# A change to a kernel

A Trainium2 kernel in raw Bass. Each change is traced through the code before it is run; then its result is given, and at the end why.

## The inputs

From the reference program:

~~~python
D_MODEL = 1024
BATCH = 1
SEQ = 512
DEPTH = 1
CHUNK = 64
EPS = 1e-6
FFN_DIM = 2816
GLA_HEADS = 4
GLA_DK = D_MODEL // 2
GLA_DV = D_MODEL
GLA_HK = GLA_DK // GLA_HEADS
GLA_HV = GLA_DV // GLA_HEADS
GLA_GK_RANK = 16
GLA_GATE_NORM = 16.0
SSM_D_INNER = 2 * D_MODEL
SSM_HEADDIM = 64
SSM_HEADS = SSM_D_INNER // SSM_HEADDIM
SSM_GROUPS = 8
SSM_HPG = SSM_HEADS // SSM_GROUPS
SSM_DSTATE = 128
SSM_CONV = 4
SSM_CONV_DIM = SSM_D_INNER + 2 * SSM_GROUPS * SSM_DSTATE
ATT_HEADS = 16
ATT_HD = D_MODEL // ATT_HEADS
ATT_W = ATT_HEADS * ATT_HD
ATT_LEFT_CHUNKS = 8
ATT_MAX_REL = 256
N_BRANCH = 3
IN_SIZES = (GLA_DK, GLA_DK, GLA_DV, GLA_DV, GLA_GK_RANK, SSM_D_INNER, SSM_CONV_DIM, SSM_HEADS, ATT_W, ATT_W, ATT_W, N_BRANCH * D_MODEL)
N_IN = sum(IN_SIZES)
kernel_name = 'hybrid_gla_ssd_chunkattn_macaron'
F32 = jnp.float32
~~~

The reference program's inputs, by name, type and shape:

~~~text
x: float32 [1, 512, 1024]
ffn1_norm: float32 [1, 1024]
ffn1_w_gate: float32 [1, 1024, 2816]
ffn1_w_up: float32 [1, 1024, 2816]
ffn1_w_down: float32 [1, 2816, 1024]
mix_norm: float32 [1, 1024]
w_in: float32 [1, 1024, 15408]
gla_w_gk: float32 [1, 16, 512]
gla_b_gk: float32 [1, 512]
gla_norm: float32 [1, 256]
ssm_conv_w: float32 [1, 4, 4096]
ssm_conv_b: float32 [1, 4096]
ssm_dt_bias: float32 [1, 32]
ssm_A_log: float32 [1, 32]
ssm_D: float32 [1, 32]
ssm_norm: float32 [1, 2048]
attn_rel_bias: float32 [1, 513, 16]
gate_bias: float32 [1, 3072]
w_branch_gla: float32 [1, 1024, 1024]
w_branch_ssm: float32 [1, 2048, 1024]
w_branch_attn: float32 [1, 1024, 1024]
w_out: float32 [1, 1024, 1024]
ffn2_norm: float32 [1, 1024]
ffn2_w_gate: float32 [1, 1024, 2816]
ffn2_w_up: float32 [1, 1024, 2816]
ffn2_w_down: float32 [1, 2816, 1024]
final_norm: float32 [1024]
~~~

## The kernel

This version passes the check below. Parts that the changes do not touch are left out, as marked.

~~~python
from contextlib import ExitStack
import numpy as np
import concourse.bass as bass
from concourse import mybir
F32 = mybir.dt.float32
F32R = mybir.dt.float32r
ALU = mybir.AluOpType
ACT = mybir.ActivationFunctionType
P = 128
T = 512
D = 1024
KT = D // P
FFN = 2816
FT = FFN // P
TT = T // P
CH = 64
NCH = T // CH
HG = 4
NG = 8
HPG = 4
HS = NG * HPG
NQ = 4
EPS = 1e-6
# ... lines 24 to 71 left out
    def read(self):
        return self.turn + 2
# ... lines 74 to 91 stand in the diff
        "gla_a_done": 1, "gla_kt_turned": 1, "gla_u_done": 2, "gla_o_done": 1, "gla_turned": 1,
        "att_s": 2, "att_s_mid": 2, "att_turned": 4, "att_pv": 2,
# ... lines 94 to 96 left out
def after(name, r, j=0):
    return PER[name] * (r + 1) + j + 1
def last(name, r):
    return PER[name] * (r + 1) + PER[name] if not isinstance(r, int) or r >= 0 else PER[name]
def build(nc, a, out):
    ctx = ExitStack()
    with ctx:
        def sb(name, shape, dt=F32, stack=None):
            return (stack or ctx).enter_context(nc.sbuf_tensor(name, shape, dt))
# ... lines 106 to 114 left out
        SH = sb("SH", [P, 2 * NG, T], F32R)
# ... lines 116 to 121 left out
        ones = sb("ones", [P, P])
        after_s = sb("after_s", [P, P])
# ... lines 124 to 129 stand in the diff
        SC = sb("SC", [P, 32, HS])
        gconv = sb("gconv", [P, 20])
        ggrp = sb("ggrp", [P, 6])
        gsc = sb("gsc", [P, 32, HPG])
# ... lines 134 to 143 left out
        MSH = sb("MSH", [P, 2 * T], F32R, early)
# ... lines 145 to 163 left out
        XT = sb("XT", [P, 2, T], F32, w)
        BT = sb("BT", [P, T], F32, w)
        CT = sb("CT", [P, T], F32, w)
        CV = sb("CV", [P, 2, T], F32, w)
# ... lines 168 to 173 left out
        XDT = sb("XDT", [P, TT, 256], F32, w)
        XTE = sb("XTE", [P, TT, 256], F32, w)
# ... lines 176 to 178 left out
        XD = sb("XD", [P, TT, 256], F32, w)
        BK = sb("BK", [P, TT, P], F32, w)
        prep = ExitStack()
        MSL = sb("MSL", [P, 2 * T], F32R, prep)
        prep.close()
        M = sb("M", [P, TT, HPG, CH], F32, w)
# ... lines 185 to 187 left out
        Y = sb("Y", [P, TT, 256], F32, w)
        ssm_dump = sb("ssm_dump", [P, 256], F32, w)
        ss4 = sb("ss4", [P, TT], F32, w)
# ... lines 191 to 202 left out
        GO = sb("GO", [P, TT, 256], F32, w)
# ... lines 204 to 222 left out
        AQ, AK = [None, None], [None, None]
# ... lines 224 to 229 left out
        PT = sb("PT", [P, 2, 2 * T], F32, w)
# ... lines 231 to 241 left out
        G = ctx.enter_context(nc.psum_tensor("G", [P, 3, T], F32))
        I01 = ctx.enter_context(nc.psum_tensor("I01", [P, 2 * T], F32))
        I2 = ctx.enter_context(nc.psum_tensor("I2", [P, T], F32))
        I34 = ctx.enter_context(nc.psum_tensor("I34", [P, 2 * T], F32))
        sems = {}
# ... lines 247 to 266 left out
        dt_act, dt_dve, dt_pe, dt_pool = sem("dt_act"), sem("dt_dve"), sem("dt_pe"), sem("dt_pool")
# ... lines 268 to 274 left out
        def inc(ins, name):
            return ins.then_inc(sems[name], 1)
        HID0, GATE0, RES0 = 2, 1, 2
        def update(c):
            bank, k = c % 2, c // 2 % 2
            return (I01, I34)[c // 4][:, bank * T + k * 256:bank * T + (k + 1) * 256]
        def bc(ap, n):
# ... lines 282 to 287 stand in the diff
            if col < 2 * T:
                return (I01, I34)[e][:, col:col + width]
# ... lines 290 to 292 left out
        def _(sp):
# ... lines 294 to 304 left out
            sp.wait_ge(consts, N_CONSTS)
# ... lines 306 to 316 left out
        def _(pool):
# ... lines 318 to 320 left out
            def link(ins):
                step[0] += 1
                ins.then_inc(consts, 1)
# ... lines 324 to 329 stand in the diff
                                         pattern=[[-1, P]], channel_multiplier=1))
            link(nc.gpsimd.affine_select(out=after_s[:], in_=ones[:], compare_op=ALU.is_gt, fill=0.0, base=0,
                                         pattern=[[-1, P]], channel_multiplier=1))
            link(nc.gpsimd.memset(after_s[CH:P, 0:CH], 0.0))
            link(nc.gpsimd.tensor_copy(after_r[:], after_s[:]))
            link(nc.gpsimd.affine_select(out=upto_t[:], in_=ones[:], compare_op=ALU.is_ge, fill=0.0, base=0,
                                         pattern=[[1, P]], channel_multiplier=-1))
            link(nc.gpsimd.memset(upto_t[0:CH, CH:P], 0.0))
            link(nc.gpsimd.tensor_copy(causal[0:CH, :], upto_t[0:CH, 0:CH]))
            link(nc.gpsimd.tensor_copy(causal[CH:P, :], upto_t[CH:P, CH:P]))
            assert step[0] == N_CONSTS
            def norm(k):
# ... lines 342 to 359 stand in the diff
                pool.wait_ge(sems["gla_var"], after("gla_var", hd))
                inc(nc.gpsimd.tensor_tensor(rstd4[:], var4[:], minus_half[:], ALU.pow), "gla_rstd")
            def ffn(f):
# ... lines 363 to 366 left out
                with pool.Fori(0, FT // 3) as i:
                    for t in range(3):
                        tile(3 * i + t + 1, (t + 1) % 3)
            def da_split():
                da = SC[:, 0:4, :].rearrange("p j h -> p (j h)")
                pool.wait_ge(dt_dve, DA_READY)
                nc.gpsimd.tensor_copy(DAH[:], da).then_inc(dt_pool, 1)
                pool.wait_ge(dt_pool, 1)
                nc.gpsimd.tensor_copy(SC[:, 24:28, :].rearrange("p j h -> p (j h)"),
                                      DAH[:].bitcast(F32)).then_inc(dt_pool, 1)
                nc.gpsimd.tensor_tensor(SC[:, 28:32, :].rearrange("p j h -> p (j h)"), da, DAH[:].bitcast(F32),
                                        ALU.subtract).then_inc(dt_pool, 1)
            for m in range(POOL_SQUARES):
# ... lines 380 to 382 left out
                dst = sq_pool if m else acc_pool
                nc.gpsimd.tensor_tensor(dst[:], h[:, m, :], h[:, m, :], ALU.mult).then_inc(pool_squared, 1)
                if m:
                    pool.wait_ge(pool_squared, 2 * m)
                    nc.gpsimd.tensor_tensor(acc_pool[:], acc_pool[:], sq_pool[:], ALU.add).then_inc(pool_squared, 1)
# ... lines 388 to 396 left out
            for m in range(KT):
                pool.wait_ge(uh_ready, 16 + m + 1)
# ... lines 399 to 407 stand in the diff
            nc.gpsimd.memset(RM[:].rearrange("p (c t) -> p c t", t=CH)[:, :, 0:1], 0.0).then_inc(gk_pool, 1)
# ... lines 409 to 419 left out
        def _(pe):
            for name, k in ROUND["tensor"].items():
                pe.sem_inc(sems[name], k)
            mm = nc.tensor.matmul
# ... lines 424 to 433 left out
            def fm(dst, n, RH, RL):
                need_slab(n)
                blocks(dst, n, 0, KT, RH, RL, True, True).then_inc(slab_done, 1)
# ... lines 437 to 456 left out
            def tm_tile(n, wn, j, thirds=range(3)):
# ... lines 458 to 460 left out
                dst = G[:, (wn + j // 2).slot, (j % 2) * 256:(j % 2 + 1) * 256]
# ... lines 462 to 473 left out
            def norm_total(k):
                pe.wait_ge(acc_updated, RES0 + 8 * k + 8)
                if k == 0:
                    pe.wait_ge(consts, N_CONSTS)
# ... lines 478 to 515 left out
            def half(c):
                return slice(CH * (c % 2), CH * (c % 2) + CH)
# ... lines 518 to 523 left out
            def dt_sums():
                pe.wait_ge(dt_dve, DA_READY)
                da = SC[:, 0:4, :].rearrange("p j h -> p (j h)")
                mm(I01[:, T:T + 128], upto_t[:], da, start=True, stop=True)
                mm(I01[:, T + 128:T + 256], after_s[:], da, start=True, stop=True)
                for c in range(NCH):
                    dst = I2[:, 32 * (c // 2):32 * (c // 2) + 32] if c % 2 else \
# ... lines 531 to 533 left out
            def ssm_turn(g):
                pe.wait_ge(sems["conv_done"], last("conv_done", g))
                pe.wait_ge(sems["ssm_lo"], last("ssm_lo", g - 1))
# ... lines 537 to 544 left out
                pe.wait_ge(sems["da_hi_masked"], last("da_hi_masked", g))
                pe.wait_ge(sems["da_lo_masked"], last("da_lo_masked", g))
                pe.wait_ge(sems["ssm_y"], after("ssm_y", g - 1, 0))
                for s in range(2):
                    dst = I34[:, s * T:(s + 1) * T]
                    mm(dst, after_r[:], MSH[:, s * T:(s + 1) * T], start=True, stop=False)
                    ins = mm(dst, after_r[:], MSL[:, s * T:(s + 1) * T], start=False, stop=True)
                inc(ins, "seg_done")
            def ssm_cb_u(g):
                pe.wait_ge(sems["b_copied"], after("b_copied", g))
                for c in range(NCH):
                    ins = mm(I2[half(c), (c // 2) * CH:(c // 2 + 1) * CH], BT[:, c * CH:(c + 1) * CH],
# ... lines 557 to 562 stand in the diff
                             start=True, stop=True)
                inc(ins, "u_done")
                pe.wait_ge(sems["decay_exp"], after("decay_exp", g))
                for c in range(4, 7):
                    ins = mm(update(c), BK[half(c), c // 2, :], XTE[half(c), c // 2, :],
# ... lines 568 to 578 stand in the diff
                pe.wait_ge(sems["ssm_chain"], last("ssm_chain", g))
                for c in range(NCH):
                    ins = mm(I34[half(c), (c // 2) * 256:(c // 2 + 1) * 256], CT[:, c * CH:(c + 1) * CH],
# ... lines 582 to 588 stand in the diff
                                                  src[:, j, f * P:(f + 1) * P], ident[:])
                inc(ins, done)
# ... lines 591 to 645 left out
            pe.wait_ge(dt_act, 6)
            SSM_KINDS = ("fm", "fm", "fm", "fm", "tm")
# ... lines 648 to 654 stand in the diff
            ssm_turn(g)
            ssm_cb_u(g)
            output_half(n + 1, wn + 1, 0)
            ssm_inter(g)
# ... lines 659 to 665 stand in the diff
            pe.wait_ge(lr_ready, 1)
            pe.wait_ge(wgk_split, 2)
            for hd in range(HG):
                dst = (I01[:, 0:T], I01[:, T:], I34[:, 0:T], I34[:, T:])[hd]
                ins = mm(dst, WGK[:, hd * P:(hd + 1) * P], LR[:], start=True, stop=True)
# ... lines 671 to 673 left out
            with pe.Fori(0, 2) as i:
# ... lines 675 to 690 left out
            def gla_u(hd):
# ... lines 692 to 694 left out
                pe.wait_ge(sems["gla_o_ready"], last("gla_o_ready", hd - 1))
# ... lines 696 to 703 left out
            def gla_o(hd):
# ... lines 705 to 711 left out
                for c in range(NCH):
                    j, s = c // 2, half(c)
                    ins = mm(I01[s, j * 256:(j + 1) * 256], GA[s, j, :], GV[s, j, :], start=False, stop=True,
# ... lines 715 to 717 left out
            project(At(N_GLA), At(W_GLA), GLA_KINDS, {})
            pe.wait_ge(gk_dve, GK_EVICTED)
# ... lines 720 to 726 stand in the diff
                    for t in range(4):
                        bank_read(At(W_ATT + 6 * q + t))
# ... lines 729 to 731 left out
                for e, i in ((1, 1), (0, 3), (1, 3), (0, 2), (1, 2), (0, 1), (1, 0), (0, 0)):
                    s = half(e)
# ... lines 734 to 753 left out
            def att_pv(q, f):
# ... lines 755 to 759 left out
                for b in range(TT):
                    for e in range(2):
                        src = PT2[:, e, :] if b == 2 else PT[:, e, PT_OFF[b]:PT_OFF[b] + (TT - b) * P]
# ... lines 763 to 781 left out
                        j, third = divmod(k - 24, 3)
                        tm_tile(n, wn, j, (third,))
# ... lines 784 to 790 stand in the diff
            BRANCH = ((NH, NL), (GH, GL), (NH, NL), (AH, AL))
            def merge2_part(kind, n, wn):
# ... lines 793 to 827 left out
        def _(act):
# ... lines 829 to 834 left out
            A = nc.scalar.activation
            def hi(n):
                if isinstance(n.value, int) and n.value >= N_SLABS:
                    return
                act.wait_ge(slab_landed[n.slot], 16 * n.turn + 16)
                if n.k >= RING:
                    act.wait_ge(slab_done, n.value - RING + 1)
                nc.scalar.copy(WH[:, n.slot, :], RAW[:, n.slot, :]).then_inc(split_hi, 1)
            def raw_hi(m, stage):
# ... lines 844 to 848 left out
                A(UH[:, bass.ds(m, 1), :].rearrange("p a t -> p (a t)"), h[:, bass.ds(m, 1), :].rearrange("p a t -> p (a t)"),
                  ACT.Copy, scale=cst[:, bass.ds((C_N1, C_NM, C_N2)[k] + m, 1)]).then_inc(uh_ready, 1)
            def square(m, k, slot, wait=True):
# ... lines 852 to 855 left out
                A(sq[:, slot, :], h[:, bass.ds(m, 1), :].rearrange("p a t -> p (a t)"), ACT.Square).then_inc(squared, 1)
# ... lines 857 to 861 left out
            def ffn(f):
                n0, nd = (N_FFN1, N_DOWN1) if f == 0 else (N_FFN2, N_DOWN2)
                act.preload_act_table_set("silu_and_others")
                def tile(ft, n, t):
# ... lines 866 to 868 left out
                    A(hid[:, t, :], hid[:, t, :], ACT.Silu).then_inc(gate_ready, 1)
# ... lines 870 to 892 left out
            def dt_exp():
                act.wait_ge(dt_dve, DT_ABS)
                A(dtw[:, 2, :], dtw[:, 1, :], ACT.Exp, scale=-1.0).then_inc(dt_act, 1)
                A(minus_a[:], cst[:, C_ALOG:C_ALOG + HS], ACT.Exp).then_inc(dt_act, 1)
            def decay_exps():
                act.wait_ge(dt_pe, 2)
                flat = SC[:].rearrange("p r h -> p (r h)")
                A(flat[:, 12 * HS:16 * HS], I01[:, T:T + 128], ACT.Exp).then_inc(dt_act, 1)
                A(flat[:, 8 * HS:12 * HS], I01[:, T + 128:T + 256], ACT.Exp).then_inc(dt_act, 1)
                for odd, src in enumerate((I01[:, T + 256:T + 384], I2[:, 0:128])):
                    A(SC[:, 16 + odd:24:2, :], src.rearrange("p (c h) -> p c h", h=HS), ACT.Exp).then_inc(dt_act, 1)
            def conv_begin(p, t, n, wn):
                raw = isinstance(p, int)
                if raw:
                    act.wait_ge(g_free[wn.slot], wn.read)
                else:
                    act.wait_ge(slab_done, n.value + 1)
                act.wait_ge(sems["conv_const"], after("conv_const", p))
                act.wait_ge(sems["conv_done"], after("conv_done", p, t - 2))
                inc(A(CV[:, t % 2, :], raw_x(t) if raw else G[:, wn.slot, :], ACT.Identity,
                      bias=gconv[:, 5 * t + 4:5 * t + 5], scale=gconv[:, 5 * t + 3:5 * t + 4]), "conv_begun")
                if not raw:
                    hi(n + 3)
            def conv_tanh(p, t, wn):
                if isinstance(p, int):
                    act.wait_ge(raw_taps, t + 1)
                else:
                    act.wait_ge(g_free[wn.slot], wn.read)
                inc(A(TH[:, t % 2, :], CV[:, t % 2, :], ACT.Tanh), "conv_tanh")
            def z_tanh(p, n, wn):
                act.wait_ge(slab_done, n.value + 2)
                act.wait_ge(sems["conv_done"], last("conv_done", p))
                for s in range(2):
                    inc(A(TH[:, s, :], G[:, (wn + s).slot, :], ACT.Tanh, scale=0.5), "z_tanh")
                hi(n + 3)
# ... lines 928 to 946 stand in the diff
                    inc(A(dstH[:, bass.ds(k0 + f, 1), :].rearrange("p a t -> p (a t)"), src[:, f * T:(f + 1) * T],
                          ACT.Copy, scale=scale[f]), name)
            ssm_norm_cols = [ggrp[:, f:f + 1] for f in range(2)]
            gla_norm_cols = [cst[:, C_GN + f:C_GN + f + 1] for f in range(2)]
            def gate_tanh(wn, slot, n, col):
                act.wait_ge(slab_done, n.value + 1)
                A(gate_th[:, slot, :], G[:, wn.slot, :], ACT.Tanh, bias=half_gate_bias[:, bass.ds(col, 1)],
                  scale=0.5).then_inc(g_free[wn.slot], 1)
            hi(At(0))
# ... lines 956 to 966 left out
            for m in range(KT):
# ... lines 968 to 970 left out
                nc.scalar.copy(NH[:, m, :], un[:, m, :]).then_inc(uh_ready, 1)
            hi(At(N_SMALL + 5))
            act.wait_ge(half_bias, 1)
            def ssm_first():
# ... lines 975 to 979 left out
                conv_begin(0, 2, n + 2, wn + 2)
                conv_tanh(0, 1, wn + 1)
                hi(n + 6)
                conv_begin(0, 3, n + 3, wn + 3)
                nc.scalar.copy(LR[:], dtv[0:LR_ROWS, :]).then_inc(lr_split, 1)
# ... lines 985 to 987 left out
                z_tanh(0, n + 4, wn + 4)
                hi(n + 8)
            def ssm_round(p, n, wn, inner):
                for t in range(4):
# ... lines 992 to 999 stand in the diff
            ssm_first()
            with act.Fori(0, NG - 1) as i:
                ssm_round(i + 1, At(N_SSM + 6, i, 6), At(W_SSM + 6, i, 6), i)
            g = NG - 1
            n, wn = At(N_MERGE1), At(W_MERGE1)
            gate_tanh(wn, 0, n, KT)
            hi(n + 3)
            ssm_copy_exp(g)
            hi(n + 4)
# ... lines 1009 to 1014 stand in the diff
            act.preload_act_table_set("natural_log_exp_and_others")
            for hd in range(HG):
                act.wait_ge(gk_dve, 2 * (hd + 1))
                A(EX[:, hd, :], EX[:, hd, :], ACT.Exp, scale=-1.0).then_inc(gk_act, 1)
                act.wait_ge(gk_act, 2 * hd + 1)
                A(EX[:, hd, :], EX[:, hd, :], ACT.Ln, bias=1.0).then_inc(gk_act, 1)
            act.preload_act_table_set("exp_and_others")
            with act.Fori(0, 2) as i:
# ... lines 1023 to 1038 left out
            def gla_proj(p, n, wn, inner):
                act.wait_ge(slab_done, n.value + 1)
                act.wait_ge(sems["gla_qt"], last("gla_qt", p - 1))
                nc.scalar.copy(QR[:], G[:, wn.slot, :]).then_inc(g_free[wn.slot], 1)
                hi(n + 3)
                if inner is not None:
                    act.wait_ge(sems["gla_kt_turned"], after("gla_kt_turned", inner))
# ... lines 1046 to 1078 left out
            def att_out(q, t, n, wn):
# ... lines 1080 to 1082 left out
                dst = (AQ, AK)[kind][par][:, f, :]
# ... lines 1084 to 1096 left out
            def att_exp(q, f, e):
                act.wait_ge(sems["att_neg"], after("att_neg", q, 2 * f + e))
                for i in range(TT):
                    o = P_OFF[i]
                    ins = A(PR[:, e, o:o + (i + 1) * P], PR[:, e, o:o + (i + 1) * P], ACT.Exp, bias=ngm[:, e, i:i + 1],
                            accum_out=rs[:, e, i:i + 1])
# ... lines 1103 to 1127 left out
            def merge2_part(nt, kind, n, wn, ahead=True):
# ... lines 1129 to 1132 left out
                if kind == 3:
                    act.wait_ge(m_final, nt + 1)
                    A(MH[:, bass.ds(nt, 1), :].rearrange("p a t -> p (a t)"),
                      merged[:, bass.ds(nt, 1), :].rearrange("p a t -> p (a t)"), ACT.Copy,
                      scale=0.5).then_inc(mh_ready, 1)
# ... lines 1138 to 1180 left out
        def _(dve):
# ... lines 1182 to 1190 left out
            def lo(n):
                if isinstance(n.value, int) and n.value >= N_SLABS:
                    return
                dve.wait_ge(split_hi, n.value + 1)
                V.tensor_tensor(WL[:, n.slot, :], RAW[:, n.slot, :], WH[:, n.slot, :].bitcast(F32),
                                ALU.subtract).then_inc(split_lo, 1)
            def accumulate(m, k, slot):
                dve.wait_ge(squared, 8 * k + m + 1)
                dve.wait_ge(acc_updated, RES0 + 8 * k + m)
                V.tensor_tensor(acc[:], acc[:], sq[:, slot, :], ALU.add).then_inc(acc_updated, 1)
# ... lines 1201 to 1208 left out
            def norm_rms(k):
                dve.wait_ge(norm_sums, k + 1)
                V.tensor_scalar(var4[:], I2[:, 0:TT], 1.0 / D, EPS, ALU.mult, ALU.add).then_inc(norm_var, 1)
# ... lines 1212 to 1214 left out
            def take_rms(k):
                dve.wait_ge(norm_bc, k + 1)
                V.tensor_copy(rms[:], I34[:, 0:T]).then_inc(rms_ready, 1)
                dve.wait_ge(rms_ready, k + 1)
            def residual(m, k, n, bank, scale):
                dve.wait_ge(slab_done, n.value + 1)
                V.scalar_tensor_tensor(tile_of(h, m), I01[:, bank * T:(bank + 1) * T], scale, tile_of(h, m),
                                       ALU.mult, ALU.add).then_inc(h_updated, 1)
# ... lines 1223 to 1260 left out
            def dt_logits():
                v, size = dtw[:, 0, :], dtw[:, 1, :]
                dve.wait_ge(dt_pe, 1)
                V.tensor_tensor(v.rearrange("p (j h) -> p j h", h=HS),
                                I01[:, 0:128].rearrange("p (j h) -> p j h", h=HS),
                                over_tiles(cst[:, C_DTB:C_DTB + HS]), ALU.add).then_inc(dt_dve, 1)
                dve.wait_ge(dt_dve, 1)
                V.scalar_tensor_tensor(size, v, -1.0, v, ALU.mult, ALU.max).then_inc(dt_dve, 1)
            def dt_reciprocal():
                dve.wait_ge(dt_act, 1)
                V.tensor_scalar(dtw[:, 3, :], dtw[:, 2, :], 2.0, None, ALU.add).then_inc(dt_dve, 1)
                dve.wait_ge(dt_dve, 3)
                V.reciprocal(dtw[:, 5, :], dtw[:, 3, :]).then_inc(dt_dve, 1)
            def dt_softplus():
# ... lines 1275 to 1277 left out
                def link(ins):
                    step[0] += 1
                    ins.then_inc(dt_dve, 1)
                    dve.wait_ge(dt_dve, step[0])
# ... lines 1282 to 1293 left out
            def dt_to_end():
                dve.wait_ge(dt_act, 6)
                te = SC[:, 8:12, :].rearrange("p j h -> p (j h)")
                V.tensor_tensor(te, te, SC[:, 4:8, :].rearrange("p j h -> p (j h)"), ALU.mult).then_inc(dt_dve, 1)
# ... lines 1298 to 1319 left out
            def conv_consts(p):
                dve.wait_ge(sems["conv_begun"], last("conv_begun", p - 1))
                inc(V.tensor_scalar(gconv[:], cst[:, bass.ds(C_CONV + 20 * p, 20)], 0.5, None, ALU.mult), "conv_const")
                dve.wait_ge(sems["conv_const"], after("conv_const", p))
# ... lines 1324 to 1333 stand in the diff
                inc(V.tensor_copy(ggrp[:], cst[:, bass.ds(C_GRP + 6 * g, 6)]), "group_norm")
            taps_n = [0]
            taps_base = [0]
            def conv_taps(p, t, n, wn, taps_back=(1, 2, 3)):
                raw = isinstance(p, int)
                cv, src = CV[:, t % 2, :], raw_x(t) if raw else G[:, wn.slot, :]
                dve.wait_ge(sems["conv_begun"], after("conv_begun", p, t))
                for back in taps_back:
                    ins = V.scalar_tensor_tensor(cv[:, back:T], src[:, 0:T - back],
# ... lines 1343 to 1348 left out
                if back == 3:
                    ins.then_inc(raw_taps if raw else g_free[wn.slot], 1)
            def conv_silu(p, t):
                dve.wait_ge(sems["conv_tanh"], after("conv_tanh", p, t))
                if t < 3:
                    dve.wait_ge(sems["cb_done" if t == 2 else "xb_turned"],
                                last("cb_done" if t == 2 else "xb_turned", p - 1))
                else:
                    dve.wait_ge(sems["inter_done"], last("inter_done", p - 1))
                dst = (XT[:, 0, :], XT[:, 1, :], BT[:], CT[:])[t]
                inc(V.scalar_tensor_tensor(dst, TH[:, t % 2, :], 1.0, CV[:, t % 2, :], ALU.add, ALU.mult), "conv_done")
            def z_silu(p, wn):
                for s in range(2):
                    dve.wait_ge(sems["z_tanh"], after("z_tanh", p, s))
                    V.scalar_tensor_tensor(ZS[:, 2 * s:2 * s + 2, :].rearrange("p j c -> p (j c)"), TH[:, s, :], 1.0,
                                           G[:, (wn + s).slot, :], ALU.add,
                                           ALU.mult).then_inc(g_free[(wn + s).slot], 1)
            def rows(k):
                return bc(gsc[:, 4 * k:4 * k + 4, :].rearrange("p j r -> p (j r)"), CH)
# ... lines 1368 to 1379 stand in the diff
                                    causal[:].unsqueeze(1).to_broadcast([P, TT, CH]), ALU.mult), "cb_masked")
                dve.wait_ge(sems["cb_masked"], after("cb_masked", g))
                dve.wait_ge(sems["decay_exp"], after("decay_exp", g))
                inc(V.tensor_tensor(M[:], M[:], CBM[:].unsqueeze(2).to_broadcast([P, TT, HPG, CH]), ALU.mult),
                    "m_ready")
            def ssm_chain(g):
                dve.wait_ge(sems["inter_done"], last("inter_done", g - 1))
                dve.wait_ge(sems["ssm_squares"], last("ssm_squares", g - 1))
                k = 0
                for c in range(7):
# ... lines 1390 to 1392 left out
                        inc(V.tensor_copy(SS[:, 1, :], u), "ssm_chain")
                        k += 1
                    else:
                        dve.wait_ge(sems["ssm_chain"], after("ssm_chain", g, k - 1))
# ... lines 1397 to 1399 left out
                        dve.wait_ge(sems["ssm_chain"], after("ssm_chain", g, k - 1))
                        inc(V.tensor_tensor(SS[:, c + 1, :], ST[:], u, ALU.add), "ssm_chain")
                        k += 1
                assert k == PER["ssm_chain"]
            def ssm_y(g):
                dve.wait_ge(sems["inter_done"], after("inter_done", g))
                dve.wait_ge(sems["ssm_turned"], last("ssm_turned", g - 1))
                yf = Y[:].rearrange("p j c -> p (j c)")
                inc(V.tensor_tensor(heads(yf), heads(I34[:]), rows(3), ALU.mult), "ssm_y")
                dve.wait_ge(sems["ssm_y"], after("ssm_y", g, 0))
# ... lines 1410 to 1424 stand in the diff
                    dve.wait_ge(sems[hi_name], after(hi_name, g, f))
                    inc(V.scalar_tensor_tensor(tile_of(dL, k0 + f), src[:, f * T:(f + 1) * T], scale[f],
                                               tile_of(dH, k0 + f).bitcast(F32), ALU.mult, ALU.subtract), name)
            def take_output(wn, gate_wn, n, slot, nt):
                dve.wait_ge(g_free[gate_wn.slot], gate_wn.read)
                dve.wait_ge(slab_done, n.value + 1)
                dst = gate_th[:, slot, :] if nt is None else tile_of(merged, nt)
                V.scalar_tensor_tensor(dst, gate_th[:, slot, :], 1.0, G[:, wn.slot, :],
                                       ALU.add, ALU.mult).then_inc(g_free[wn.slot], 1)
            def merge2_part(nt, kind, n, wn, gate_wn):
                if kind in (1, 3):
# ... lines 1436 to 1439 left out
                    V.tensor_tensor(tile_of(merged, nt), tile_of(merged, nt), gate_th[:, kind // 2, :],
                                    ALU.add).then_inc(m_final if kind == 3 else m_sum, 1)
# ... lines 1442 to 1461 left out
            dve.wait_ge(consts, N_CONSTS)
            ffn(0)
            norm_mixer()
            def ssm_first():
# ... lines 1466 to 1476 left out
                conv_silu(0, 1)
                conv_taps(0, 2, n + 2, wn + 2)
                lo(n + 6)
                conv_silu(0, 2)
                conv_taps(0, 3, n + 3, wn + 3)
                conv_silu(0, 3)
                dve.wait_ge(lr_split, 1)
                V.tensor_tensor(LR[64:LR_ROWS, :], dtv[64:LR_ROWS, :], LR[64:LR_ROWS, :].bitcast(F32),
# ... lines 1485 to 1490 stand in the diff
                lo(n + 8)
            def ssm_round(p, n, wn, inner):
                conv_consts(p)
# ... lines 1494 to 1508 stand in the diff
                evict_lo(I01, SH, SL, 2 * inner, ssm_norm_cols, "ssm_hi", inner, "ssm_lo")
                group_scalars(p)
                lo(n + 8)
            ssm_norm_cols = [ggrp[:, f:f + 1] for f in range(2)]
            gla_norm_cols = [cst[:, C_GN + f:C_GN + f + 1] for f in range(2)]
            ssm_first()
            with dve.Fori(0, NG - 1) as i:
# ... lines 1516 to 1536 left out
            for hd in range(HG):
                src = (I01[:, 0:T], I01[:, T:], I34[:, 0:T], I34[:, T:])[hd]
                V.tensor_scalar(BB[:, hd, :], src, cst[:, C_GB + hd:C_GB + hd + 1], None, ALU.add).then_inc(gk_dve, 1)
# ... lines 1540 to 1552 left out
            for hd in range(HG):
# ... lines 1554 to 1558 left out
                V.tensor_tensor_scan(BB[:, hd, :], RM[:], TB[:, hd % 2, :], 0.0, ALU.mult, ALU.add).then_inc(gk_dve, 1)
# ... lines 1560 to 1564 left out
            def gla_proj(p, n, wn, inner):
# ... lines 1566 to 1587 left out
                dve.wait_ge(sems["gla_o_ready"], last("gla_o_ready", p - 1))
# ... lines 1589 to 1608 left out
            def gla_out(hd):
                dve.wait_ge(sems["gla_squares"], last("gla_squares", hd))
                inc(V.tensor_scalar(var4[:], gss4[:], 4.0 / 256, 4 * EPS, ALU.mult, ALU.add), "gla_var")
                dve.wait_ge(sems["gla_rstd"], last("gla_rstd", hd))
                dve.wait_ge(sems["gla_turned"], last("gla_turned", hd - 1))
# ... lines 1614 to 1618 left out
            def att_score(q, f, e):
# ... lines 1620 to 1624 left out
                for i in (3, 2, 0, 1):
                    o, wd = P_OFF[i], (i + 1) * P
                    inc(V.tensor_tensor_reduce(out=PR[:, e, o:o + wd], in0=head_psum(e, o, wd), in1=bias[:, e, T - wd:T],
                                               scale=1.0, scalar=-3.0e38, op0=ALU.add, op1=ALU.max,
                                               accum_out=mx[:, e, i:i + 1]), "att_scored")
# ... lines 1630 to 1697 left out
            norm_rms(3)
            dve.wait_ge(norm_bc, 4)
# ... lines 1700 to 1706 stand in the diff
GK_EVICTED = 2 * HG
P_OFF = {3: 0, 2: 512, 0: 896, 1: 1024}
PT_OFF = {0: 0, 1: 512, 3: 896, 2: 1024}
# ... lines 1710 to 1795 left out
~~~

## The check

Each version is built for the chip and then run in the instruction-level simulator with its race detector on. The run must end, and the outputs must be finite and agree with the reference within bounds. A version can fail by a data race, a semaphore race, a deadlock, NaN or inf, wrong values, a read of memory that it has not written, or a refusal by the build. The simulator fills memory that was never written with NaN and refuses most reads of bytes that still belong to an earlier tile.

## Change 1, to the kernel above

~~~diff
--- before.py
+++ after.py
@@ -74,18 +74,18 @@
 ROUND = {
     "scalar": {
         "conv_begun": 4, "conv_tanh": 4, "x_copied": 1, "b_copied": 1, "decay_exp": 1, "z_tanh": 2,
-        "ssm_squares": 4, "ssm_hi": 2,
+        "ssm_squares": 4, "ssm_scaled_act": 2, "ssm_hi": 2,
         "gla_exp": 1, "gla_kt_copied": 1, "gla_r_tanh": 2, "gla_squares": 4, "gla_hi": 2,
         "att_p": 4, "att_pt_a": 4, "att_hi": 2,
     },
     "vector": {
         "conv_const": 1, "group_const": 1, "group_norm": 1, "da_hi_masked": 1, "xdt_ready": 1, "xte_ready": 1, "cb_masked": 1,
-        "m_ready": 1, "conv_done": 4, "ssm_chain": 13, "ssm_y": 4, "ssm_var": 1, "ssm_scaled": 4, "ssm_lo": 2,
+        "m_ready": 1, "conv_done": 4, "ssm_chain": 13, "ssm_y": 4, "ssm_scaled": 2, "ssm_lo": 2,
         "gla_t": 2, "gla_qh": 1, "gla_qt": 1, "gla_kh": 1, "gla_a_masked": 1, "gla_chain": 7, "gla_var": 1,
         "gla_o_ready": 4, "gla_lo": 2,
         "att_scored": 16, "att_neg": 4, "att_recip": 4, "att_scaled": 16, "att_pt_b": 6, "att_lo": 2,
     },
-    "gpsimd": {"da_lo_masked": 1, "xd_ready": 1, "ssm_rstd": 1, "gla_rstd": 1},
+    "gpsimd": {"da_lo_masked": 1, "ssm_var": 1, "ssm_rstd": 1, "gla_rstd": 1},
     "tensor": {
         "xb_turned": 1, "seg_done": 1, "cb_done": 1, "u_done": 2, "intra_done": 1, "inter_done": 1,
         "ssm_turned": 1,
@@ -124,6 +124,7 @@
         upto_t = sb("upto_t", [P, P])
         causal = sb("causal", [P, CH])
         minus_half = sb("minus_half", [P, TT])
+        four_eps = sb("four_eps", [P, TT])
         LR = sb("LR", [LR_ROWS, T], F32R)
         var4 = sb("var4", [P, TT])
         rstd4 = sb("rstd4", [P, TT])
@@ -282,6 +283,7 @@
             return ap.unsqueeze(len(ap.shape)).to_broadcast(list(ap.shape) + [n])
         def raw_x(t):
             return (XT[:, 0, :], XT[:, 1, :], BT[:], CT[:])[t]
+        causal_all = causal[:].unsqueeze(1).unsqueeze(1).to_broadcast([P, TT, HPG, CH])
         def over_tiles(ap):
             return ap.unsqueeze(1).to_broadcast([P, TT, HS])
         def head_psum(e, col, width):
@@ -324,6 +326,7 @@
                 pool.wait_ge(consts, step[0])
             link(nc.gpsimd.memset(ones[:], 1.0))
             link(nc.gpsimd.memset(minus_half[:], -0.5))
+            link(nc.gpsimd.memset(four_eps[:], 4 * EPS))
             link(nc.gpsimd.memset(wgk_raw, 0.0))
             link(nc.gpsimd.memset(ident[:], 0.0))
             link(nc.gpsimd.affine_select(out=ident[:], in_=ident[:], compare_op=ALU.not_equal, fill=1.0, base=0,
@@ -342,18 +345,15 @@
                 pool.wait_ge(norm_var, k + 1)
                 nc.gpsimd.tensor_tensor(rstd4[:], var4[:], minus_half[:], ALU.pow).then_inc(norm_rstd, 1)
             def da_lo(g):
-                pool.wait_ge(sems["group_const"], after("group_const", g))
                 pool.wait_ge(sems["intra_done"], last("intra_done", g - 1))
-                inc(nc.gpsimd.tensor_tensor(MSL[:].rearrange("p (q t) -> p q t", t=CH),
-                                            bc(gsc[:, 28:32, :].rearrange("p j r -> p (j r)"), CH),
-                                            causal[:].unsqueeze(1).to_broadcast([P, TT * HPG, CH]), ALU.mult),
+                inc(nc.gpsimd.tensor_tensor(MSL[:].rearrange("p (j r t) -> p j r t", j=TT, t=CH),
+                                            bc(SC[:, 28:32, bass.ds(HPG * g, HPG)], CH), causal_all, ALU.mult),
                     "da_lo_masked")
             def ssm(g):
-                pool.wait_ge(sems["xte_ready"], after("xte_ready", g))
-                pool.wait_ge(sems["group_norm"], after("group_norm", g))
-                d = ggrp[:, 2:6].unsqueeze(1).unsqueeze(3).to_broadcast([P, TT, HPG, CH])
-                x4 = XD[:].rearrange("p j (r c) -> p j r c", r=HPG)
-                inc(nc.gpsimd.tensor_tensor(x4, x4, d, ALU.mult), "xd_ready")
+                pool.wait_ge(sems["ssm_squares"], last("ssm_squares", g))
+                pool.wait_ge(sems["ssm_scaled"], last("ssm_scaled", g - 1))
+                pool.wait_ge(sems["ssm_scaled_act"], last("ssm_scaled_act", g - 1))
+                inc(nc.gpsimd.tensor_tensor(var4[:], ss4[:], four_eps[:], ALU.add), "ssm_var")
                 pool.wait_ge(sems["ssm_var"], after("ssm_var", g))
                 inc(nc.gpsimd.tensor_tensor(rstd4[:], var4[:], minus_half[:], ALU.pow), "ssm_rstd")
             def gla(hd):
@@ -399,9 +399,12 @@
                 nc.gpsimd.tensor_tensor(NL[:, m, :], un[:, m, :], NH[:, m, :].bitcast(F32),
                                         ALU.subtract).then_inc(ul_ready, 1)
             da_split()
-            with pool.Fori(0, NG) as i:
-                da_lo(i)
+            pool.wait_ge(dt_pool, DA_SPLIT)
+            da_lo(0)
+            with pool.Fori(0, NG - 1) as i:
+                da_lo(i + 1)
                 ssm(i)
+            ssm(NG - 1)
             pool.wait_ge(sems["ssm_lo"], last("ssm_lo", NG - 1))
             nc.gpsimd.memset(RM[:], 1.0).then_inc(gk_pool, 1)
             pool.wait_ge(gk_pool, 1)
@@ -557,6 +560,7 @@
                              CT[:, c * CH:(c + 1) * CH], start=True, stop=True)
                 inc(ins, "cb_done")
                 pe.wait_ge(sems["xte_ready"], after("xte_ready", g))
+                pe.wait_ge(sems["xdt_ready"], after("xdt_ready", g))
                 pe.wait_ge(sems["x_copied"], after("x_copied", g))
                 for c in range(4):
                     ins = mm(update(c), BK[half(c), c // 2, :], XTE[half(c), c // 2, :],
@@ -568,11 +572,11 @@
                              start=True, stop=True)
                 inc(ins, "u_done")
             def ssm_intra():
-                for c in range(NCH):
-                    j, s = c // 2, half(c)
+                for j in range(TT):
                     for rr in range(HPG):
-                        ins = mm(I01[s, j * 256 + rr * CH:j * 256 + (rr + 1) * CH], M[s, j, rr, :],
-                                 XDT[s, j, rr * CH:(rr + 1) * CH], start=True, stop=True)
+                        for s in (half(0), half(1)):
+                            ins = mm(I01[s, j * 256 + rr * CH:j * 256 + (rr + 1) * CH], M[s, j, rr, :],
+                                     XDT[s, j, rr * CH:(rr + 1) * CH], start=True, stop=True)
                 inc(ins, "intra_done")
             def ssm_inter(g):
                 pe.wait_ge(sems["m_ready"], after("m_ready", g))
@@ -582,7 +586,8 @@
                              SS[:, c, :], start=True, stop=True)
                 inc(ins, "inter_done")
             def turn_back(src, dst, ready, g, done):
-                pe.wait_ge(sems[ready], last(ready, g))
+                for name in ready:
+                    pe.wait_ge(sems[name], last(name, g))
                 for f in range(2):
                     for j in range(TT):
                         ins = nc.tensor.transpose(dst[:, f * T + j * P:f * T + (j + 1) * P],
@@ -648,7 +653,7 @@
             with pe.Fori(0, NG - 1) as i:
                 project(At(N_SSM + 6, i, 6), At(W_SSM + 6, i, 6), SSM_KINDS, {
                     0: lambda: ssm_turn(i), 1: lambda: ssm_cb_u(i), 3: lambda: (ssm_inter(i), ssm_intra()),
-                    7: lambda: turn_back(Y, I01, "ssm_scaled", i, "ssm_turned")})
+                    7: lambda: turn_back(Y, I01, ("ssm_scaled", "ssm_scaled_act"), i, "ssm_turned")})
             g = NG - 1
             n, wn = At(N_MERGE1), At(W_MERGE1)
             output(n, wn, NH, NL)
@@ -659,7 +664,7 @@
             ssm_intra()
             output(n + 2, wn + 2, NH, NL)
             output_half(n + 3, wn + 3, 0)
-            turn_back(Y, I01, "ssm_scaled", g, "ssm_turned")
+            turn_back(Y, I01, ("ssm_scaled", "ssm_scaled_act"), g, "ssm_turned")
             need_slab(n + 4)
             output_part(n + 4, wn + 1, KT, 2 * KT - 2, SH, SL, False, False)
             pe.wait_ge(sems["ssm_lo"], last("ssm_lo", NG - 1))
@@ -720,7 +725,7 @@
             for hd in range(HG - 1):
                 project(At(N_GLA + 6 * (hd + 1)), At(W_GLA + 6 * (hd + 1)), GLA_KINDS, {
                     0: lambda: gla_a(hd), 1: lambda: gla_u(hd), 4: lambda: gla_o(hd),
-                    8: lambda: turn_back(GO, I34, "gla_o_ready", hd, "gla_turned")})
+                    8: lambda: turn_back(GO, I34, ("gla_o_ready",), hd, "gla_turned")})
             def att_s(q, f):
                 par = q % 2
                 if f == 0:
@@ -784,7 +789,7 @@
             hd = HG - 1
             for begin, end, then in (
                     (0, 6, lambda: gla_a(hd)), (6, 10, lambda: gla_u(hd)), (10, 18, lambda: gla_o(hd)),
-                    (18, 28, lambda: turn_back(GO, I34, "gla_o_ready", hd, "gla_turned"))):
+                    (18, 28, lambda: turn_back(GO, I34, ("gla_o_ready",), hd, "gla_turned"))):
                 att_pieces(0, begin, end)
                 then()
             att_pieces(0, 28, PIECES)
@@ -928,19 +933,28 @@
             def ssm_copy_exp(g):
                 act.wait_ge(sems["xb_turned"], after("xb_turned", g))
                 act.wait_ge(sems["ssm_y"], last("ssm_y", g - 1))
-                inc(nc.scalar.copy(XD[:].rearrange("p j c -> p (j c)"), I01[:]), "x_copied")
+                act.wait_ge(sems["group_norm"], after("group_norm", g))
+                for rr in range(HPG):
+                    ins = A(XD[:, :, rr * CH:(rr + 1) * CH],
+                            I01[:].rearrange("p (j c) -> p j c", j=TT)[:, :, rr * CH:(rr + 1) * CH], ACT.Copy,
+                            scale=ggrp[:, 2 + rr:3 + rr])
+                inc(ins, "x_copied")
                 act.wait_ge(sems["u_done"], last("u_done", g - 1))
                 inc(nc.scalar.copy(BK[:].rearrange("p j c -> p (j c)"), I2[:]), "b_copied")
                 act.wait_ge(sems["seg_done"], after("seg_done", g))
                 inc(A(M[:].rearrange("p j r t -> p (j r t)"), I34[:], ACT.Exp), "decay_exp")
-            def squares(src, dump, dst, name, g):
+            def squares(src, dump, dst, name, g, scale=1.0):
                 for j in range(TT):
                     act.wait_ge(sems[name], after(name, g, j - 1))
-                    inc(A(dump[:], src(j), ACT.Square, accum_out=dst[:, j:j + 1]), name)
+                    inc(A(dump[:], src(j), ACT.Square, scale=scale, accum_out=dst[:, j:j + 1]), name)
             def ssm_squares(g):
                 act.wait_ge(sems["ssm_y"], last("ssm_y", g))
                 act.wait_ge(sems["ssm_chain"], last("ssm_chain", g))
-                squares(lambda j: Y[:, j, :], ssm_dump, ss4, "ssm_squares", g)
+                squares(lambda j: Y[:, j, :], ssm_dump, ss4, "ssm_squares", g, 1.0 / 16)
+            def ssm_scale(g):
+                act.wait_ge(sems["ssm_rstd"], last("ssm_rstd", g))
+                for j in range(TT // 2):
+                    inc(A(Y[:, j, :], Y[:, j, :], ACT.Copy, scale=rstd4[:, j:j + 1]), "ssm_scaled_act")
             def evict_hi(src, dstH, k0, scale, turned, g, name):
                 act.wait_ge(sems[turned], last(turned, g))
                 for f in range(2):
@@ -992,8 +1006,10 @@
                     conv_begin(p, t, n + t, wn + t)
                     if t == 0:
                         ssm_copy_exp(inner)
+                    if t == 3:
+                        ssm_squares(inner)
                     conv_tanh(p, t, wn + t)
-                ssm_squares(inner)
+                ssm_scale(inner)
                 z_tanh(p, n + 4, wn + 4)
                 evict_hi(I01, SH, 2 * inner, ssm_norm_cols, "ssm_turned", inner, "ssm_hi")
                 hi(n + 8)
@@ -1009,6 +1025,7 @@
             gate_tanh(wn + 2, 1, n + 2, KT + 1)
             hi(n + 5)
             ssm_squares(g)
+            ssm_scale(g)
             evict_hi(I01, SH, 2 * g, ssm_norm_cols, "ssm_turned", g, "ssm_hi")
             for s in (6, 7, 8):
                 hi(n + s)
@@ -1324,10 +1341,10 @@
             def group_scalars(g):
                 inc(V.tensor_copy(gsc[:], SC[:, :, bass.ds(HPG * g, HPG)]), "group_const")
                 dve.wait_ge(sems["group_const"], after("group_const", g))
-                dve.wait_ge(sems["intra_done"], last("intra_done", g - 1))
-                da = gsc[:, 24:28, :].rearrange("p j r -> p (j r)")
-                inc(V.tensor_tensor(MSH[:].rearrange("p (q t) -> p q t", t=CH), bc(da, CH),
-                                    causal[:].unsqueeze(1).to_broadcast([P, TT * HPG, CH]), ALU.mult), "da_hi_masked")
+            def da_hi(g):
+                dve.wait_ge(sems["seg_done"], after("seg_done", g - 1))
+                inc(V.tensor_tensor(MSH[:].rearrange("p (j r t) -> p j r t", j=TT, t=CH),
+                                    bc(SC[:, 24:28, bass.ds(HPG * g, HPG)], CH), causal_all, ALU.mult), "da_hi_masked")
             def group_norm(g):
                 dve.wait_ge(sems["ssm_hi"], last("ssm_hi", g - 1))
                 dve.wait_ge(sems["ssm_lo"], last("ssm_lo", g - 1))
@@ -1368,12 +1385,12 @@
             def heads(ap):
                 return ap.rearrange("p (q c) -> p q c", c=CH)
             def ssm_x(g):
-                dve.wait_ge(sems["x_copied"], after("x_copied", g))
+                dve.wait_ge(sems["xb_turned"], after("xb_turned", g))
+                inc(V.tensor_tensor(XTE[:].rearrange("p j (r c) -> p (j r) c", c=CH), heads(I01[:]), rows(2),
+                                    ALU.mult), "xte_ready")
                 dve.wait_ge(sems["intra_done"], last("intra_done", g - 1))
-                inc(V.tensor_tensor(XDT[:].rearrange("p j (r c) -> p (j r) c", c=CH), heads(XD[:].rearrange("p j c -> p (j c)")), rows(1),
+                inc(V.tensor_tensor(XDT[:].rearrange("p j (r c) -> p (j r) c", c=CH), heads(I01[:]), rows(1),
                                     ALU.mult), "xdt_ready")
-                inc(V.tensor_tensor(XTE[:].rearrange("p j (r c) -> p (j r) c", c=CH), heads(XD[:].rearrange("p j c -> p (j c)")), rows(2),
-                                    ALU.mult), "xte_ready")
             def ssm_m(g):
                 dve.wait_ge(sems["cb_done"], after("cb_done", g))
                 inc(V.tensor_tensor(CBM[:], I2[:, 0:256].rearrange("p (j t) -> p j t", t=CH),
@@ -1410,15 +1427,13 @@
                 dve.wait_ge(sems["intra_done"], after("intra_done", g))
                 inc(V.tensor_tensor(yf, yf, I01[:], ALU.add), "ssm_y")
                 dve.wait_ge(sems["ssm_y"], after("ssm_y", g, 1))
-                dve.wait_ge(sems["xd_ready"], after("xd_ready", g))
+                dve.wait_ge(sems["x_copied"], after("x_copied", g))
                 inc(V.tensor_tensor(yf, yf, XD[:].rearrange("p j c -> p (j c)"), ALU.add), "ssm_y")
                 dve.wait_ge(sems["ssm_y"], after("ssm_y", g, 2))
                 inc(V.tensor_tensor(yf, yf, ZS[:].rearrange("p j c -> p (j c)"), ALU.mult), "ssm_y")
             def ssm_scale(g):
-                dve.wait_ge(sems["ssm_squares"], last("ssm_squares", g))
-                inc(V.tensor_scalar(var4[:], ss4[:], 1.0 / 256, 4 * EPS, ALU.mult, ALU.add), "ssm_var")
                 dve.wait_ge(sems["ssm_rstd"], last("ssm_rstd", g))
-                for j in range(TT):
+                for j in range(TT // 2, TT):
                     inc(V.tensor_scalar(Y[:, j, :], Y[:, j, :], rstd4[:, j:j + 1], None, ALU.mult), "ssm_scaled")
             def evict_lo(src, dH, dL, k0, scale, hi_name, g, name):
                 for f in range(2):
@@ -1485,6 +1500,7 @@
                                 ALU.subtract).then_inc(lr_ready, 1)
                 dt_to_end()
                 dve.wait_ge(dt_pool, DA_SPLIT)
+                da_hi(0)
                 group_scalars(0)
                 z_silu(0, wn + 4)
                 lo(n + 7)
@@ -1494,15 +1510,16 @@
                 group_norm(inner)
                 for t in range(4):
                     conv_taps(p, t, n + t, wn + t)
-                    lo(n + t + 3)
                     if t == 0:
                         ssm_x(inner)
+                    lo(n + t + 3)
                     if t == 1:
                         ssm_m(inner)
                         ssm_chain(inner)
-                    if t == 3:
+                    conv_silu(p, t)
+                    if t == 2:
                         ssm_y(inner)
-                    conv_silu(p, t)
+                da_hi(p)
                 ssm_scale(inner)
                 z_silu(p, wn + 4)
                 lo(n + 7)
@@ -1700,7 +1717,7 @@
             for m in range(KT):
                 V.scalar_tensor_tensor(h[:, m, :], h[:, m, :], cst[:, C_NF + m:C_NF + m + 1], I34[:, 0:T],
                                        ALU.mult, ALU.mult).then_inc(out_ready, 1)
-N_CONSTS = 12
+N_CONSTS = 13
 DT_ABS, DA_READY = 2, 18
 DA_SPLIT = 3
 POOL_SQUARES = 4
~~~

### Trace

1. Hunks in order.
- ROUND: `ssm_scaled_act` 2 on scalar; `ssm_scaled` 4 to 2; `ssm_var` moves to gpsimd; `xd_ready` goes.
- `four_eps` tile, one more Pool const link, `causal_all` view, N_CONSTS 13.
- Pool: `da_lo` reads SC 28:32 and runs one group ahead. `ssm` computes var4 from ss4.
- PE: an `xdt_ready` wait in `ssm_cb_u`; `ssm_intra` reordered; `turn_back` takes a tuple.
- ACT: XD is scaled out of I01 in four copies; squares get scale 1/16 and move to t == 3; half of Y is scaled by ACT.
- DVE: `da_hi` split off; `ssm_x` reads I01 instead of XD; `ssm_y` moves to t == 2; the `lo` call moves behind `ssm_x`; `ssm_scale` keeps j = 2, 3.

2. Counters. `ssm_scaled_act` starts at 2 and gains 2 per group, so `last(.., 0)` = 2*1+2 = 4, met after group 0's j = 0, 1. `ssm_scaled` likewise: DVE increments for j = 2 and 3. For Pool at i = 0, `last(.., i - 1)` = 2, the initial value; at group 7, last(6) = 16 = 2+14. `ssm_var` starts at 1; after(0) = 2 follows Pool's add. The Pool and ACT initial loops are left out, though the printed PE one iterates ROUND. No ROUND sem has two engines incrementing it. The const chain had 12 links; one memset makes 13, matching the assert.

3. Does MSL overwrite live data? MSL is allocated in `prep`, closed, then M follows. MSL is 2*512*4 = 4096 bytes; M is 4*4*64*4 = 4096 bytes, so both share bytes. Pool's first trip writes `da_lo(1)` after `intra_done` last(0) = 2, when PE has finished reading M of group 0. `decay_exp(1)` writes M only after `seg_done(1)`, which follows the MSL matmuls. The middle trip i = 3 waits for intra(3); the last trip, i = 6, writes group 7. Ordered both ways. `da_lo(0)` now lacks the `group_const` wait and can run earlier than LR and dt_to_end work. Whether M's bytes overlap a preamble buffer still in use depends on allocations left out. Its source SC 28:32 is closed by `pool.wait_ge(dt_pool, DA_SPLIT)`.

4. MSH: `da_hi(p)` waits seg_done after(p-1). For p = 1 that is 2, group 0's seg completion, so PE has read MSH. DVE is also already past `ssm_y(inner)`, which waits for intra. `da_hi(0)` waits for 1, the initial value, after DVE's DA_SPLIT wait covers SC 24:28. Operand shapes: SC slice [P,4,4] broadcast to [P,4,4,64], `causal_all` the same, output view the same. The partition is dim 0 everywhere. All Pool operands are SBUF.

5. I01 after the turn. PE signals `xb_turned`; ACT copies I01 to XD, DVE reads I01 into XTE and XDT. PE next writes I01 in update(0..3), after `xte_ready`, `xdt_ready` and `x_copied`. All three readers are covered, so the new wait closes the overwrite. Between ACT and DVE no wait orders the two reads: before, DVE read XD after `x_copied`. The Trainium skill's PSUM page states that two engines on one bank and quadrant collide on silicon, reads against reads included. That is a real hardware exposure. No bytes are written, so a race detector based on conflicting accesses has no hazard here; whether this one models read-read bank use is not shown. The suspicion stays open as the main risk.

6. XD and ggrp. ACT's XD write waits for `ssm_y` last(g-1), the last XD reader. `scale=ggrp[:, 2 + rr:3 + rr]` is written by `group_norm(g)`, now waited by ACT. The next overwrite waits for `ssm_hi` last(g-1), issued by ACT after its x copies, and completion order on ScalarE's strict FIFO covers them. `ssm_y` adds XD after `x_copied`. The column order r*64+c matches the former D multiplication. XTE's previous readers, both u groups, lie before chain(g-1), whose u waits are partly left out; XDT waits for intra(g-1).

7. Variance. Before: ss/256 + 4*EPS. Now Square(y/16) sums to ss/256, and Pool adds four_eps = 4*EPS. Equal. ACT rewrites ss4 in group g after `ssm_y` last(g), which DVE issues after its `ssm_scale(g-1)` waited for `ssm_rstd`; Pool's ss4 read precedes that. rstd4 is overwritten only after both scale counters of g-1. The GLA use of var4 on DVE follows DVE's `ssm_rstd` wait; GLA's rstd4 write on Pool follows `ssm_lo` last(NG-1), which descends from `ssm_turned` and so from ACT's scale reads.

8. Y. ACT scales j = 0, 1 in place after `ssm_rstd`, hence after all squares; DVE takes j = 2, 3. The bytes are disjoint. `turn_back` waits for both counters, and `ssm_y(g+1)` writes Y only after `ssm_turned(g)`.

9. Is there a cycle in a round? inner = 0, p = 1. ACT: conv_begin(0) with hi(n+3), then the copy waits for `xb_turned(0)` and `group_norm(0)`; DVE issues group_norm first. DVE: taps 0, ssm_x, lo(n+3). PE's turn needs conv_done of group 0, MSH and MSL of group 0, all earlier. Then cb_u gets x_copied, xte, xdt. At t = 1, DVE does ssm_m and the chain, then conv_silu(1). At t = 2: taps, lo(n+5), conv_silu(2) needing ACT's tanh 2, which precedes squares; then `ssm_y` needs inter and intra, PE hook 3. PE needs slab n+3, whose hi and lo are issued at t = 0, and a G slot freed by taps 0. ACT at t = 3 issues conv_begin(3), then waits for `ssm_y`, which needs nothing later from ACT. Pool does da_lo(1) after intra(0), then ssm(0) after squares. ACT's scale follows. No cycle on the printed lines; `project` is left out. The final group goes through DVE lines left out; ACT's new `group_norm(7)` wait needs that call to come before ssm_m there.

10. BT, CT and ZS. conv_silu(p,2) waits for cb_done, conv_silu(p,3) for inter_done of p-1; both stand in front of the writes. ZS is read by ssm_y before z_silu(p), which waits for z_tanh, issued by ACT after it saw `ssm_rstd`.

11. `ssm_intra` covers the same 32 (j, rr, s) blocks. Every matmul has start and stop True. The two halves use different partition quadrants, so one's bit clear does not touch the other's, and neither accumulates.

12. Weighing: no overwritten operand, miscount or cycle was found. The riskiest new access is `ssm_x` reading I01; the overwrite is closed by `pe.wait_ge(sems["xdt_ready"], after("xdt_ready", g))`, while the simultaneous ACT/DVE read of the same banks remains a possible bank conflict if it is checked. Next comes the earlier `da_lo(0)`. The forecast is a pass, with B as the alternative.

Verdict before the run: it passes the check (chance of passing: 66 in 100).

### Result

The version failed with a data race.

~~~text
PsumBankConflict: PSUM bank conflict (core 0): DVE READ(I01) and the earlier Activation READ(I01) both use PSUM bank 3, partitions 0-31, and nothing orders them: the earlier instruction is Activation instruction #181 and engine DVE is only synchronized with Activation instructions through #176.
Prior Instruction I-5932 : ACT Activation out=[dt.float32@XD_set+192:[[1024, 128], [256, 4], [1, 64]]] in=[dt.float32@I01_set+192:[[1024, 128], [256, 4], [1, 64]], 0, dt.float32@ggrp_set+5:[[6, 128], [1, 1]], 0] func=ActivationFunctionType.Copy  update:S[x_copied]++1
Current Instruction I-7759 : DVE TensorTensor wait:S[xb_turned]>=R[DVE_tmp_7740] out=[dt.float32@XTE_set:[[1024, 128], [1, 1024]]] in=[dt.float32@I01_set:[[1024, 128], [1, 1024]], dt.float32@gsc_set+32:[[128, 128], [1, 16], [0, 64]]] op=AluOpType.mult  update:S[xte_ready]++1
~~~

## Trying a fix

Step 5 found it: Activation #181 reads `I01` for `x_copied`, and the DVE `TensorTensor` for `xte_ready` waits only on `xb_turned`, leaving both on bank 3, partitions 0-31. The repair must order these reads; waiting for `x_copied` restores the former order and keeps the direct `I01` reads.

~~~diff
--- before.py
+++ after.py
@@ -1386,5 +1386,5 @@
                 return ap.rearrange("p (q c) -> p q c", c=CH)
             def ssm_x(g):
-                dve.wait_ge(sems["xb_turned"], after("xb_turned", g))
+                dve.wait_ge(sems["x_copied"], after("x_copied", g))
                 inc(V.tensor_tensor(XTE[:].rearrange("p j (r c) -> p (j r) c", c=CH), heads(I01[:]), rows(2),
                                     ALU.mult), "xte_ready")
~~~

`x_copied` rises on the fourth copy, so both DVE reads follow all four ACT reads, and the turn too. No count or space changes. In `ssm_round`, `group_norm(inner)` precedes `ssm_x(inner)`, so ACT's new wait is met. The last group's DVE lines are left out; `group_norm` standing after `ssm_x` there would deadlock, though likely it does not. The early `da_lo(0)` could hide a second fault. A pass is favoured. Chance of passing: 80 in 100.

The patched version passed the check.

The run confirms that waiting for `x_copied` cures the fault: ACT's four reads of I01 come before DVE's two. It leaves the direct I01 reads in place and gives up the overlap of the copies with them. Making ACT wait for `xdt_ready` before its copies would order the same reads the other way round; that was not run, and for the last group it also rests on DVE lines left out. That the last group did not deadlock bears out the try's guess about left-out lines; the patched version was not run on a chip.

## Why change 1 failed

The deciding rule comes from the Trainium skill's PSUM page: two engines on one bank and 32-partition quadrant collide, reads against reads included. Before the change `ssm_x` read XD in SBUF, so DVE had no I01 read there. On a chip, reads that overlap in time raise `PSUM_COLLISION` and mostly return wrong data, so the fault is not only the simulator's (this kernel was not run on a chip).

The trace in hindsight. Step 5 found the exact pair and the rule, then discounted it with "No bytes are written, so a race detector based on conflicting accesses has no hazard here". That assumed what the detector does, although the step added that its treatment of such reads "is not shown". The check reports the two reads as a data race.

The printed code was enough: both engines wait for `xb_turned`, and on DVE `x_copied` is first waited for in `ssm_y`, much later. Step 12 repeated the doubt with "if it is checked" and ranked the pass above it.

The counts in step 2, the 4096-byte sizes of step 3 and the 32 blocks of step 11 recount correctly. The doubt in step 3 about an early `da_lo(0)` is not settled by the printed lines, but the patched version keeps that early call and passed.

To carry over. When a change makes a second engine read or write PSUM, as here by reading a tile directly instead of its SBUF copy, check that some chain of waits orders the two engines' accesses to each shared bank and quadrant. A common wait on the producer does not order them, and read against read is a conflict.
